# A change to a kernel

A Trainium2 kernel in Tile for eight cores. Each change is traced through the code before it is run; then its result is given, and at the end why.

## The inputs

From the reference program:

~~~python
D_MODEL = 1024
BATCH = 1
SEQ = 1024
DEPTH = 1
GRID_W = 64
CTX_LEN = 256
SSD_HEADS = 16
SSD_HEAD_DIM = 64
SSD_INNER = SSD_HEADS * SSD_HEAD_DIM
SSD_GROUPS = 2
SSD_STATE = 128
SSD_CONV = 5
SSD_CHUNK = 128
SSD_XBC = SSD_INNER + 2 * SSD_GROUPS * SSD_STATE
SSD_COLS = SSD_XBC + 2 * SSD_HEADS
FFT_GROUPS = 4
FFT_GROUP_DIM = 128
FFT_WIDTH = FFT_GROUPS * FFT_GROUP_DIM
GMLP_GROUPS = 4
GMLP_GROUP_DIM = 128
GMLP_WIDTH = GMLP_GROUPS * GMLP_GROUP_DIM
GMLP_CHUNK = 128
N_BRANCH = 3
D_FF = 2816
FFN_CONV = 3
EPS = 1e-6
OFF_DT = SSD_XBC
OFF_Z = SSD_COLS
OFF_FFT = OFF_Z + SSD_INNER
OFF_GMLP = OFF_FFT + FFT_WIDTH
OFF_GATE = OFF_GMLP + 2 * GMLP_WIDTH
IN_COLS = OFF_GATE + N_BRANCH * D_MODEL
IN_SPLIT = (OFF_DT, OFF_Z, OFF_FFT, OFF_GMLP, OFF_GATE)
kernel_name = "hybrid_ssd_fnet_gmlp_convffn_dit"
_first_inputs = setup_float32
_narrow_inputs = setup_float32
~~~

The reference program's inputs, by name, type and shape, before any split over the cores:

~~~text
x: bfloat16 [1, 1024, 1024]
c: bfloat16 [1, 1024]
ctx: bfloat16 [1, 256, 1024]
c_ctx: bfloat16 [1024]
w_mod: bfloat16 [1, 1024, 6144]
b_mod: bfloat16 [1, 6144]
norm1_w: bfloat16 [1, 1024]
w_in: bfloat16 [1, 1024, 7200]
ssd_conv_w: bfloat16 [1, 5, 1536]
ssd_conv_b: bfloat16 [1, 1536]
ssd_a_log: bfloat16 [1, 2, 16]
ssd_dt_bias: bfloat16 [1, 2, 16]
ssd_d: bfloat16 [1, 16]
ssd_norm_w: bfloat16 [1, 1024]
gmlp_w_s: bfloat16 [1, 4, 128, 128]
gmlp_b_s: bfloat16 [1, 4, 128]
w_ssd_o: bfloat16 [1, 1024, 1024]
w_fft_o: bfloat16 [1, 512, 1024]
w_gmlp_o: bfloat16 [1, 512, 1024]
w_out: bfloat16 [1, 1024, 1024]
norm2_w: bfloat16 [1, 1024]
ffn_w_up: bfloat16 [1, 1024, 5632]
ffn_conv_w: bfloat16 [1, 3, 5632]
ffn_conv_b: bfloat16 [1, 5632]
ffn_w_down: bfloat16 [1, 2816, 1024]
final_norm_w: bfloat16 [1024]
~~~

## The kernel

This version passes the check below.

~~~python
import math
import numpy as np
import ml_dtypes
from concourse import mybir
import concourse.bass as bass
AF = mybir.ActivationFunctionType
OP = mybir.AluOpType
BF = mybir.dt.bfloat16
F32 = mybir.dt.float32
EPS = 1e-6
RG = [list(range(8))]
def input_shard_spec():
    return {}
def _consts():
    i = np.arange(128)
    k, q = i[:, None], i[None, :]
    ident = (k == q)
    cst = np.concatenate([ident, k <= q, k >= q, np.ones((128, 128)), k > q, k < q], axis=1)
    ang = 2 * np.pi * np.outer(i, i) / 128.0
    s = 1.0 / math.sqrt(128.0)
    dft = np.stack([np.concatenate([np.cos(ang[:, 64 * h:64 * h + 64]), np.sin(ang[:, 64 * h:64 * h + 64])], axis=1)
                    for h in (0, 1, 0, 1, 0, 1, 0, 1)]) * s
    l = np.arange(512).reshape(4, 128)
    kk = np.arange(512)
    seq = np.zeros((128, 4, 2, 2, 512), np.float64)
    for par in range(2):
        a = 2 * np.pi * ((l[:, :, None] * (2 * kk + par)[None, None, :]) % 1024) / 1024.0
        seq[:, :, par, 0, :] = np.cos(a).transpose(1, 0, 2) / 32.0
        seq[:, :, par, 1, :] = -np.sin(a).transpose(1, 0, 2) / 32.0
    b = ml_dtypes.bfloat16
    return cst.astype(np.float32).astype(b), dft.astype(b), seq.reshape(128, 8192).astype(b)
def kernel(tc, ins, outs):
    nc = tc.nc
    V, A, G, T, SY = nc.vector, nc.scalar, nc.gpsimd, nc.tensor, nc.sync
    DEP = mybir.DependencyInfo(mybir.DependencyClass.Sync, mybir.DependencyReason.DATA)
    def gate(load, after):
        if after is not None:
            tc.add_manual_dep(load.ins, after.ins.name, DEP, reason="pace")
        return load
    cst_np, dft_np, seq_np = _consts()
    cst_d = nc.inline_tensor(cst_np, name="cst_tab")
    dft_d = nc.inline_tensor(dft_np, name="dft_tab")
    seq_d = nc.inline_tensor(seq_np, name="seq_tab")
    pid = SY.partition_id()
    pida = A.partition_id()
    def mm(out, lhsT, rhs, start, stop):
        return T.matmul(out, lhsT, rhs, start=start, stop=stop)
    with tc.sbuf_pool(name="P", bufs=1) as P, tc.psum_pool(name="PS", bufs=1) as PP:
        def ps(shape, dt=F32):
            return PP.tile(shape, dt, tag="ps", name="ps", bufs=5)
        def pj(shape, dt=F32):
            return PP.tile(shape, dt, tag="pj", name="pj", bufs=3)
        w_in = ins["w_in"][0].rearrange("(k p) c -> p k c", p=128)
        cst = P.tile([128, 6, 128], BF, name="cst")
        x_own = P.tile([128, 1024], BF, name="x_own")
        grecv = P.tile([128, 8, 384], BF, name="grecv")
        fgrecv = [P.tile([128, 8, 64], BF, name="fgrecv%d" % h) for h in range(2)]
        yrecv = P.tile([128, 8, 130], BF, name="yrecv")
        prmA = P.tile([128, 56], F32, name="prmA")
        prm = P.tile([128, 40], F32, name="prm")
        fcp = P.tile([128, 4, 44], F32, name="fcp")
        ab = P.tile([128, 2, 512], F32, name="ab")
        A2 = P.tile([128, 8], F32, name="A2")
        SH2 = P.tile([128, 8], F32, name="SH2")
        g12b = P.tile([128, 2, 1024], BF, name="g12b")
        fnwb = P.tile([128, 1024], BF, name="fnwb")
        ident = cst[:, 0, :]
        mh = P.tile([128, 2], F32, name="mh")
        V.memset(mh[:], -0.5)
        def rsq(ap):
            G.tensor_tensor(ap, ap, mh[:ap.shape[0], 0:ap.shape[1]], OP.pow)
        WA = P.tile([128, 8, 1024], BF, tag="WA", name="wssd")
        WB = P.tile([128, 8, 1024], BF, tag="WB", name="wfg")
        WC = P.tile([128, 8, 1024], BF, tag="WC", name="wout")
        hlT = P.tile([128, 8, 1280], BF, tag="K20b", name="hlT")
        xq = [P.tile([128, 4, 1024], BF, tag="K20a%d" % h, name="xq%d" % h) for h in range(2)]
        xq.append(P.tile([128, 2, 1024], BF, tag="K10", name="xq2"))
        wmod1 = P.tile([128, 8, 256], BF, tag="K4", name="wmod1")
        w_tok = P.tile([128, 8, 768], BF, tag="K12b", name="w_tok")
        S_ctx = tc.sbuf_pool(name="S", bufs=1)
        S = S_ctx.__enter__()
        pre = S.tile([128, 1], F32, name="pre")
        A.activation(pre[:], mh[:, 0:1], AF.Silu)
        grp = pid // 4
        g4 = pid // 2
        offs = [pid * 128, 1024 + grp * 128, 1280 + grp * 128]
        cv = S.tile([128, 2, 8], BF, name="cv")
        A.dma_start(out=cv[:, 0, :], in_=ins["c"][0].rearrange("(p k) -> p k", p=128))
        A.dma_start(out=cv[:, 1, :], in_=ins["c_ctx"].rearrange("(p k) -> p k", p=128))
        cstr = cst_d[:, :].rearrange("p (a b) -> p a b", a=6)
        A.dma_start(out=cst[:, 0, :], in_=cstr[:, 0, :])
        prowA = S.tile([56, 128], BF, name="prowA")
        A.dma_start(out=prowA[0:8, :], in_=ins["norm1_w"][0].rearrange("(a b) -> a b", b=128))
        A.dma_start(out=prowA[8:56, :], in_=ins["b_mod"][0].rearrange("(a b) -> a b", b=128))
        wm = ins["w_mod"][0].rearrange("(p k) c -> p k c", p=128)
        xv = ins["x"][0].rearrange("(q c p) f -> q p c f", q=2, p=128)
        SY.dma_start(out=xq[0][:, 0:2, :], in_=xv[0, :, 0:2, :])
        SY.dma_start(out=xq[0][:, 2:4, :], in_=xv[0, :, 2:4, :])
        SY.dma_start(out=wmod1[:], in_=wm[:, :, bass.ds(pid * 256, 256)])
        SY.dma_start(out=xq[1][:, 0:2, :], in_=xv[1, :, 0:2, :])
        SY.dma_start(out=xq[1][:, 2:4, :], in_=xv[1, :, 2:4, :])
        sc = S.tile([128, 8, 2], BF, name="silc")
        A.activation(sc[:].rearrange("p k v -> p v k"), cv[:], AF.Silu)
        sm1i = S.tile([128, 4], F32, name="sm1i")
        sm1 = S.tile([128, 16, 2], F32, name="sm1")
        pm = ps([128, 4])
        for t in range(2):
            for k in range(8):
                mm(pm[:, 2 * t:2 * t + 2], wmod1[:, k, t * 128:(t + 1) * 128], sc[:, k, :], k == 0, k == 7)
        first = V.tensor_copy(sm1i[:], pm[:])
        gate(SY.dma_start(out=xq[2][:], in_=ins["ctx"][0].rearrange("(c p) f -> p c f", p=128)), first)
        w_dt = S.tile([128, 8, 2, 2], BF, name="w_dt")
        for d in range(2):
            SY.dma_start(out=w_dt[:, :, d, :], in_=w_in[:, :, bass.ds(1536 + 16 * d + pid * 2, 2)])
        w_xbc = P.tile([128, 8, 3, 128], BF, tag="wx", name="w_xbc")
        for j in (2, 0, 1):
            SY.dma_start(out=w_xbc[:, :, j, :], in_=w_in[:, :, bass.ds(offs[j], 128)])
        prow = S.tile([40, 128], BF, name="prow")
        SY.dma_start(out=prow[0:8, :], in_=ins["norm2_w"][0].rearrange("(a b) -> a b", b=128))
        SY.dma_start(out=prow[8:16, :], in_=ins["ssd_norm_w"][0].rearrange("(a b) -> a b", b=128))
        cw = ins["ssd_conv_w"][0]
        cbv = ins["ssd_conv_b"]
        for j in (2, 0, 1):
            SY.dma_start(out=prow[16 + 5 * j:21 + 5 * j, :], in_=cw[:, bass.ds(offs[j], 128)])
            SY.dma_start(out=prow[31 + j:32 + j, :], in_=cbv[:, bass.ds(offs[j], 128)])
        SY.dma_start(out=prow[34:35, :], in_=ins["gmlp_b_s"][0][bass.ds(g4, 1), :])
        hc = S.tile([128, 10], BF, name="hc")
        SY.dma_start(out=hc[:, 0:4].rearrange("p (a b) -> p a b", a=2),
                     in_=ins["ssd_dt_bias"][0][:, bass.ds(pid * 2, 2)].partition_broadcast(128))
        SY.dma_start(out=hc[:, 4:8].rearrange("p (a b) -> p a b", a=2),
                     in_=ins["ssd_a_log"][0][:, bass.ds(pid * 2, 2)].partition_broadcast(128))
        SY.dma_start(out=hc[:, 8:10], in_=ins["ssd_d"][0][bass.ds(pid * 2, 2)].partition_broadcast(128))
        SY.dma_start(out=cst[:, 1:6, :], in_=cstr[:, 1:6, :])
        w_f = S.tile([128, 8, 128], BF, name="w_f")
        SY.dma_start(out=w_f[:], in_=w_in[:, :, bass.ds(2592 + g4 * 128, 128)])
        dftc = S.tile([128, 128], BF, name="dftc")
        SY.dma_start(out=dftc[:], in_=dft_d[bass.ds(pid, 1), :, :].rearrange("a p c -> (a p) c"))
        SY.dma_start(out=w_tok[:, :, 0:128], in_=w_in[:, :, bass.ds(1568 + pid * 128, 128)])
        SY.dma_start(out=w_tok[:, :, 128:192], in_=w_in[:, :, bass.ds(3104 + pid * 64, 64)])
        SY.dma_start(out=w_tok[:, :, 192:256], in_=w_in[:, :, bass.ds(3616 + pid * 64, 64)])
        SY.dma_start(out=w_tok[:, :, 384:768], in_=w_in[:, :, bass.ds(4128 + pid * 384, 384)])
        with tc.collective(replica_groups=RG, shared_outs=[sm1[:]], sems=1) as cc:
            inc = cc.remote_dma_broadcast_einops(sm1[:].rearrange("p (r t) v -> p r (t v)", r=8), sm1i[:],
                                                 remote_sem=cc.sems[0], repeat="R p f -> S p R f")
            cc.wait_inc(cc.sems[0], inc, acquire=[sm1[:]])
        ptp = pj([128, 56], BF)
        T.transpose(ptp[:], prowA[:], ident[:56, :56])
        V.tensor_copy(prmA[:], ptp[:])
        NW1, BM = 0, 8
        mod1 = S.tile([128, 16, 2], F32, name="mod1")
        A1 = S.tile([128, 8, 2], F32, name="A1")
        with tc.high_priority():
            V.tensor_tensor(mod1[:], sm1[:], prmA[:, BM:BM + 16].unsqueeze(2).to_broadcast([128, 16, 2]), OP.add)
            V.scalar_tensor_tensor(A1[:], mod1[:, 8:16, :], 1.0,
                                   prmA[:, NW1:NW1 + 8].unsqueeze(2).to_broadcast([128, 8, 2]), OP.add, OP.mult)
        ss = S.tile([128, 10], F32, name="ss")
        dgr = S.tile([128, 10, 128], BF, tag="dg", name="dgr")
        def stats(p2):
            for c in (2 * p2, 2 * p2 + 1):
                xc = xq[c // 4][:, c % 4, :]
                if c not in (1, 3, 5):
                    sq = S.tile([128, 1024], BF, tag="sq", name="sq")
                    A.activation(sq[:], xc, AF.Square, accum_out=ss[:, c:c + 1])
                else:
                    sq = S.tile([128, 1024], BF, tag="sqd", name="sqd")
                    V.tensor_tensor_reduce(sq[:], xc, xc, 1.0, 0.0, OP.mult, OP.add, ss[:, c:c + 1])
            sp = ss[:, 2 * p2:2 * p2 + 2]
            V.tensor_scalar(sp, sp, 1.0 / 1024, EPS, OP.mult, OP.add)
            rsq(sp)
            for c in (2 * p2, 2 * p2 + 1):
                V.tensor_scalar(dgr[:, c, :], ident, ss[:, c:c + 1], None, OP.mult)
        for q in range(2):
            stats(2 * q)
            stats(2 * q + 1)
            banks = [(pj if k % 8 in (1, 3, 5) else ps)([128, 4, 128]) for k in range(8)]
            for c in range(4):
                for k in range(8):
                    mm(banks[k][:, c, :], xq[q][:, c, k * 128:(k + 1) * 128], dgr[:, 4 * q + c, :], True, True)
            for k in range(8):
                o = hlT[:, k, q * 512:(q + 1) * 512].rearrange("p (c t) -> p c t", c=4)
                if k % 2 == 0:
                    A.activation(o, banks[k][:], AF.Identity, bias=mod1[:, k, 0:1], scale=A1[:, k, 0:1])
                else:
                    V.tensor_scalar(o, banks[k][:], A1[:, k, 0:1], mod1[:, k, 0:1], OP.mult, OP.add)
        stats(4)
        for k2 in range(4):
            bank = (ps, pj)[k2 % 2]([128, 2, 2, 128])
            for q in range(2):
                for c in range(2):
                    k = 2 * k2 + q
                    mm(bank[:, q, c, :], xq[2][:, c, k * 128:(k + 1) * 128], dgr[:, 8 + c, :], True, True)
            for q in range(2):
                k = 2 * k2 + q
                o = hlT[:, k, 1024:1280].rearrange("p (c t) -> p c t", c=2)
                if k2 % 2 == 0:
                    last_ev = A.activation(o, bank[:, q], AF.Identity, bias=mod1[:, k, 1:2], scale=A1[:, k, 1:2])
                else:
                    V.tensor_scalar(o, bank[:, q], A1[:, k, 1:2], mod1[:, k, 1:2], OP.mult, OP.add)
        ptp2 = ps([128, 40], BF)
        T.transpose(ptp2[:, 0:35], prow[0:35, :], ident[:35, :35])
        V.tensor_copy(prm[:, 0:35], ptp2[:, 0:35])
        NW2, SNW, CW, CB, BS = 0, 8, 16, 31, 34
        dg = S.tile([128, 2, 5, 128], BF, tag="dg", name="dg")
        for j in range(2):
            for t in range(5):
                V.tensor_scalar(dg[:, j, t, :], ident, prm[:, CW + 5 * j + t:CW + 5 * j + t + 1], None, OP.mult)
        wmod2 = P.tile([128, 8, 512], BF, tag="K10", name="wmod2")
        SY.dma_start(out=x_own[:], in_=ins["x"][0][bass.ds(pid * 128, 128), :])
        gate(SY.dma_start(out=wmod2[:], in_=wm[:, :, bass.ds(2048 + pid * 512, 512)]), None)
        seqA = [P.tile([128, 2, 2, 2, 512], BF, tag="K20a%d" % h, name="seq%d" % h) for h in range(2)]
        for h in range(2):
            SY.dma_start(out=seqA[h][:], in_=seq_d[:, 4096 * h:4096 * h + 4096].rearrange(
                "p (c a b k) -> p c a b k", c=2, a=2, b=2))
        wsr = S.tile([128, 128], BF, name="wsr")
        gate(SY.dma_start(out=wsr[:], in_=ins["gmlp_w_s"][0][bass.ds(g4, 1), :, :].rearrange("a q s -> (a q) s")), None)
        frow = [S.tile([88, 128], BF, name="frow%d" % i) for i in range(2)]
        fw = ins["ffn_conv_w"][0].rearrange("j (a b) -> j a b", b=128)
        for j in range(3):
            gate(SY.dma_start(out=frow[j // 2][44 * (j % 2):44 * (j % 2) + 44, :], in_=fw[j]), None)
        gate(SY.dma_start(out=frow[1][44:88, :], in_=ins["ffn_conv_b"][0].rearrange("(a b) -> a b", b=128)), None)
        gate(SY.dma_start(out=fnwb[:], in_=ins["final_norm_w"][:].partition_broadcast(128)), None)
        for h in range(2):
            gate(SY.dma_start(out=WB[:, 4 * h:4 * h + 4, :], in_=ins[("w_fft_o", "w_gmlp_o")[h]][0].rearrange("(k p) c -> p k c", p=128)), None)
        for h in range(2):
            gate(SY.dma_start(out=WA[:, 4 * h:4 * h + 4, :], in_=ins["w_ssd_o"][0].rearrange("(k p) c -> p k c", p=128)[:, 4 * h:4 * h + 4, :]), None)
        for h in range(2):
            gate(SY.dma_start(out=WC[:, 4 * h:4 * h + 4, :], in_=ins["w_out"][0].rearrange("(k p) c -> p k c", p=128)[:, 4 * h:4 * h + 4, :]), None)
        cT = [S.tile([128, 1284], BF, name="cT%d" % j) for j in range(3)]
        def off(c):
            return c * 128 if c < 8 else 1028 + (c - 8) * 128
        for j in (2, 0, 1):
            raw = S.tile([128, 1288], BF, tag="raw", name="raw", bufs=2)
            V.memset(raw[:, 0:2], 0.0)
            V.memset(raw[:, 1026:1030], 0.0)
            V.memset(raw[:, 1286:1288], 0.0)
            for n3, (t0, n, o) in enumerate(((0, 512, 2), (512, 512, 514), (1024, 256, 1030))):
                pr = pj([128, 512])
                for k in range(8):
                    mm(pr[:, :n], w_xbc[:, k, j, :], hlT[:, k, t0:t0 + n], k == 0, k == 7)
                if n3 == 0:
                    V.tensor_copy(raw[:, o:o + n], pr[:, :n])
                else:
                    A.copy(raw[:, o:o + n], pr[:, :n])
            if j == 2:
                pdt = ps([128, 10, 4])
                for c in range(10):
                    for k in range(8):
                        mm(pdt[:, c, :], hlT[:, k, c * 128:(c + 1) * 128], w_dt[:, k, :, :].rearrange("p a b -> p (a b)"), k == 0, k == 7)
            cb = prm[:, CB + j:CB + j + 1]
            if j == 2:
                acc = S.tile([128, 1284], F32, tag="acc", name="acc")
                V.tensor_scalar(acc[:], raw[:, 0:1284], prm[:, CW + 5 * j:CW + 5 * j + 1], cb, OP.mult, OP.add)
                for t in range(1, 5):
                    V.scalar_tensor_tensor(acc[:], raw[:, t:t + 1284], prm[:, CW + 5 * j + t:CW + 5 * j + t + 1], acc[:],
                                           OP.mult, OP.add)
                A.activation(cT[j][:], acc[:], AF.Silu)
            else:
                for (t0, n) in ((0, 512), (512, 512), (1028, 256)):
                    pc = ps([128, 512])
                    for t in range(5):
                        mm(pc[:, :n], dg[:, j, t, :], raw[:, t0 + t:t0 + t + n], t == 0, t == 4)
                    A.activation(cT[j][:, t0:t0 + n], pc[:, :n], AF.Silu, bias=cb)
        xT, BT, CT = cT
        w_fT = S.tile([128, 8, 128], BF, tag="w_fT", name="w_fT")
        pf = pj([128, 8, 128], BF)
        for k in range(8):
            T.transpose(pf[:, k, :], w_f[:, k, :], ident)
        A.copy(w_fT[:], pf[:])
        for h in range(2):
            pw = pj([128, 4, 128])
            for k in range(4):
                mm(pw[:, k, :], w_fT[:, 4 * h + k, :], dftc[:], True, True)
            A.copy(w_tok[:, 4 * h:4 * h + 4, 256:384], pw[:])
        hcf = S.tile([128, 10], F32, name="hcf")
        V.tensor_copy(hcf[:], hc[:])
        eal = S.tile([128, 4], F32, name="eal")
        gate(A.activation(eal[:], hcf[:, 4:8], AF.Exp), last_ev)
        dtv = S.tile([128, 10, 4], F32, name="dtv")
        V.tensor_tensor(dtv[:], pdt[:], hcf[:, 0:4].unsqueeze(1).to_broadcast([128, 10, 4]), OP.add)
        dte = S.tile([128, 10, 4], F32, name="dte")
        A.activation(dte[:], dtv[:], AF.Abs)
        A.activation(dte[:], dte[:], AF.Exp, scale=-1.0)
        A.activation(dte[:], dte[:], AF.Ln, bias=1.0)
        dt = S.tile([128, 10, 4], F32, name="dt")
        V.scalar_tensor_tensor(dt[:], dtv[:], 0.0, dte[:], OP.max, OP.add)
        la = S.tile([128, 10, 4], F32, name="la")
        V.scalar_tensor_tensor(la[:], dt[:], -1.0, eal[:].unsqueeze(1).to_broadcast([128, 10, 4]), OP.mult, OP.mult)
        lhl = S.tile([128, 2, 40], BF, name="lhl")
        laf = la[:].rearrange("p c j -> p (c j)")
        V.tensor_copy(lhl[:, 0, :], laf)
        V.tensor_tensor(lhl[:, 1, :], laf, lhl[:, 0, :], OP.subtract)
        pcum = ps([128, 5, 40])
        for kd in range(5):
            for b in range(2):
                mm(pcum[:, kd, :], cst[:, kd + 1, :], lhl[:, b, :], b == 0, b == 1)
        E = S.tile([128, 5, 10, 4], F32, name="E")
        A.activation(E[:].rearrange("p a c j -> p a (c j)"), pcum[:], AF.Exp)
        Ein = S.tile([128, 8, 4], F32, name="Ein")
        V.tensor_copy(Ein[:, :, 0:2], E[:, 0, 0:8, 0:2])
        V.tensor_copy(Ein[:, :, 2:4], E[:, 1, 0:8, 2:4])
        idD = S.tile([128, 2, 128], BF, name="idD")
        for h in range(2):
            V.tensor_scalar(idD[:, h, :], ident, hcf[:, 8 + h:9 + h], None, OP.mult)
        sm2i = S.tile([128, 8], F32, name="sm2i")
        sm2 = S.tile([128, 32, 2], F32, name="sm2")
        pm2 = pj([128, 8])
        for t in range(4):
            for k in range(8):
                mm(pm2[:, 2 * t:2 * t + 2], wmod2[:, k, t * 128:(t + 1) * 128], sc[:, k, :], k == 0, k == 7)
        V.tensor_copy(sm2i[:], pm2[:])
        with tc.collective(replica_groups=RG, shared_outs=[sm2[:]], sems=1) as cc:
            inc = cc.remote_dma_broadcast_einops(sm2[:].rearrange("p (r t) v -> p r (t v)", r=8), sm2i[:],
                                                 remote_sem=cc.sems[0], repeat="R p f -> S p R f")
            cc.wait_inc(cc.sems[0], inc, acquire=[sm2[:]])
        x_tok = S.tile([128, 10, 128], BF, tag="raw", bufs=2, name="x_tok")
        B_tok = S.tile([128, 10, 128], BF, tag="raw", bufs=2, name="B_tok")
        for src, dst in ((xT, x_tok), (BT, B_tok)):
            for (c0, n) in ((0, 8), (8, 2)):
                pt = ps([128, 8, 128], BF)
                for c in range(n):
                    T.transpose(pt[:, c, :], src[:, off(c0 + c):off(c0 + c) + 128], ident)
                V.tensor_copy(dst[:, c0:c0 + n, :], pt[:, 0:n, :])
        xdt = P.tile([128, 8, 4, 64], BF, tag="K10", name="xdt")
        xw = S.tile([128, 10, 4, 64], BF, name="xw")
        wE = S.tile([128, 10, 4], F32, name="wE")
        for d in range(2):
            V.tensor_tensor(wE[:, :, 2 * d:2 * d + 2], E[:, 3 + d, :, 2 * d:2 * d + 2], dt[:, :, 2 * d:2 * d + 2], OP.mult)
        xt4 = x_tok[:].rearrange("p c (h e) -> p c h e", h=2)
        for d in range(2):
            V.tensor_tensor(xw[:, :, 2 * d:2 * d + 2, :], xt4,
                            wE[:, :, 2 * d:2 * d + 2].unsqueeze(3).to_broadcast([128, 10, 2, 64]), OP.mult)
        for d in range(2):
            G.tensor_tensor(xdt[:, :, 2 * d:2 * d + 2, :], xt4[:, 0:8],
                            dt[:, 0:8, 2 * d:2 * d + 2].unsqueeze(3).to_broadcast([128, 8, 2, 64]), OP.mult)
        st = S.tile([128, 10, 4, 64], BF, tag="acc", name="st")
        for c2 in range(5):
            pst = ps([128, 2, 256])
            for q in range(2):
                c = 2 * c2 + q
                mm(pst[:, q, :], B_tok[:, c, :], xw[:, c, :, :].rearrange("p a e -> p (a e)"), True, True)
            A.copy(st[:, 2 * c2:2 * c2 + 2, :, :].rearrange("p c a e -> p c (a e)"), pst[:])
        prev = P.tile([128, 8, 4, 64], BF, tag="K4", name="prev")
        for d, eng, order in ((0, V, [8, 9] + list(range(8))), (1, G, [9, 8] + list(range(7, -1, -1)))):
            cur = None
            for n, c in enumerate(order):
                if c < 8:
                    A.copy(prev[:, c, 2 * d:2 * d + 2, :], cur[:])
                if n == 9:
                    break
                nxt = S.tile([128, 2, 64], F32, tag="S%d" % d, name="Sst", bufs=2)
                if n == 0:
                    eng.tensor_copy(nxt[:], st[:, c, 2 * d:2 * d + 2, :])
                elif d == 0:
                    for h in range(2):
                        eng.scalar_tensor_tensor(nxt[:, h, :], cur[:, h, :], E[:, 2, c, 2 * d + h:2 * d + h + 1],
                                                 st[:, c, 2 * d + h, :], OP.mult, OP.add)
                else:
                    eng.tensor_tensor(nxt[:], cur[:], E[:, 2, c, 2 * d:2 * d + 2].unsqueeze(2).to_broadcast([128, 2, 64]), OP.mult)
                    eng.tensor_tensor(nxt[:], nxt[:], st[:, c, 2 * d:2 * d + 2, :], OP.add)
                cur = nxt
        sz = S.tile([128, 8, 128], BF, name="sz")
        uv = S.tile([128, 8, 128], BF, tag="sqd", name="uv")
        Pt = S.tile([128, 8, 128], BF, tag="sq", name="Pt")
        tokmm = []
        for c in range(8):
            pa = pj([128, 384])
            for k in range(8):
                i = mm(pa[:], hlT[:, k, c * 128:(c + 1) * 128], w_tok[:, k, 0:384], k == 0, k == 7)
            tokmm.append(i)
            tz = S.tile([128, 2, 128], F32, tag="tz", name="tz", bufs=2)
            x2 = S.tile([128, 128], F32, tag="x2", name="x2", bufs=2)
            A.copy(Pt[:, c, :], pa[:, 256:384])
            A.activation(tz[:, 0, :], pa[:, 0:128], AF.Tanh, scale=0.5)
            A.activation(x2[:], pa[:, 128:256], AF.Square, scale=math.sqrt(0.044715))
            V.scalar_tensor_tensor(x2[:], x2[:], 1.0, pa[:, 128:256], OP.add, OP.mult)
            A.activation(tz[:, 1, :], x2[:], AF.Tanh, scale=math.sqrt(2 / math.pi))
            V.scalar_tensor_tensor(sz[:, c, :], tz[:, 0, :], 1.0, pa[:, 0:128], OP.add, OP.mult)
            V.scalar_tensor_tensor(uv[:, c, :], tz[:, 1, :], 1.0, pa[:, 128:256], OP.add, OP.mult)
        gsend = P.tile([128, 8, 384], BF, tag="wx", name="gsend")
        gmm = []
        def gate_unit(u):
            j, n = u % 3, u // 3
            pg = pj([128, 512])
            for k in range(8):
                mm(pg[:], w_tok[:, k, 384 + j * 128:384 + (j + 1) * 128], hlT[:, k, n * 512:(n + 1) * 512], k == 0, k == 7)
            A.activation(gsend[:, 4 * n:4 * n + 4, j * 128:(j + 1) * 128], pg[:].rearrange("p (c t) -> p c t", c=4),
                         AF.Tanh, scale=0.5)
        gate_unit(0)
        gate_unit(1)
        mod2 = S.tile([128, 32], F32, name="mod2")
        V.tensor_tensor(mod2[:], sm2[:, :, 0], prmA[:, BM + 16:BM + 48], OP.add)
        V.scalar_tensor_tensor(A2[:], mod2[:, 16:24], 1.0, prm[:, NW2:NW2 + 8], OP.add, OP.mult)
        V.tensor_copy(SH2[:], mod2[:, 8:16])
        for gi, t0 in ((0, 0), (1, 24)):
            for h in range(2):
                gb = S.tile([128, 4, 128], BF, tag="gb", name="gb", bufs=2)
                G.tensor_copy(gb[:], mod2[:, t0 + 4 * h:t0 + 4 * h + 4].unsqueeze(2).to_broadcast([128, 4, 128]))
                pg = pj([128, 4, 128])
                for k in range(4):
                    mm(pg[:, k, :], gb[:, k, :], ident, True, True)
                A.mul(g12b[:, gi, h * 512:(h + 1) * 512], pg[:].rearrange("p a b -> p (a b)"), (0.5, 1.0)[gi])
        for i in range(2):
            pfr = pj([128, 88], BF)
            T.transpose(pfr[:], frow[i][:], ident[:88, :88])
            V.tensor_copy(fcp[:, 2 * i:2 * i + 2, :], pfr[:].rearrange("p (a b) -> p a b", a=2))
        for k in range(8):
            V.tensor_tensor(WC[:, k, :], WC[:, k, :], g12b[:, 0, :], OP.mult)
        ysend = P.tile([128, 8, 130], BF, name="ysend")
        yssq = S.tile([128, 8], F32, name="yssq")
        for c in range(8):
            R = S.tile([128, 2, 2, 128], BF, tag="R", name="R", bufs=3)
            for d in range(2):
                for h in range(2):
                    V.tensor_scalar(R[:, d, h, :], cst[:, 1 + d, :], la[:, c, 2 * d + h:2 * d + h + 1], None, OP.mult)
            pd = ps([128, 2, 256])
            for d in range(2):
                mm(pd[:, d, :], cst[:, 4 + d, :], R[:, d, :, :].rearrange("p h q -> p (h q)"), True, True)
            L = S.tile([128, 2, 2, 128], BF, tag="L", name="L", bufs=3)
            A.activation(L[:].rearrange("p d h q -> p d (h q)"), pd[:], AF.Exp)
            pcb = ps([128, 128])
            o = off(c)
            mm(pcb[:], BT[:, o:o + 128], CT[:, o:o + 128], True, True)
            cbm = S.tile([128, 2, 128], BF, tag="cbm", name="cbm", bufs=2)
            V.tensor_tensor(cbm[:], pcb[:].unsqueeze(1).to_broadcast([128, 2, 128]), cst[:, 1:3, :], OP.mult)
            for h in range(2):
                V.tensor_tensor(L[:, :, h, :], L[:, :, h, :], cbm[:], OP.mult)
            py = ps([128, 384])
            for h in range(2):
                yh = py[:, 64 * h:64 * h + 64]
                mm(yh, idD[:, h, :], x_tok[:, c, 64 * h:64 * h + 64], True, False)
                for d in range(2):
                    mm(yh, L[:, d, h, :], xdt[:, c, 2 * d + h, :], False, d == 1)
            mm(py[:, 128:384], CT[:, o:o + 128], prev[:, c, :, :].rearrange("p a e -> p (a e)"), True, True)
            yo = S.tile([128, 4, 64], F32, tag="yo", name="yo", bufs=2)
            V.tensor_tensor(yo[:], py[:, 128:384].rearrange("p (a e) -> p a e", a=4),
                            Ein[:, c, :].unsqueeze(2).to_broadcast([128, 4, 64]), OP.mult)
            yy = S.tile([128, 128], F32, tag="yy", name="yy", bufs=2)
            V.tensor_tensor(yy[:], yo[:, 0:2, :].rearrange("p a e -> p (a e)"), yo[:, 2:4, :].rearrange("p a e -> p (a e)"), OP.add)
            V.tensor_tensor(yy[:], yy[:], py[:, 0:128], OP.add)
            V.tensor_tensor(ysend[:, c, 0:128], yy[:], sz[:, c, :], OP.mult)
            last_y = A.activation(yy[:], ysend[:, c, 0:128], AF.Square, accum_out=yssq[:, c:c + 1])
            if c in (0, 1, 3, 5):
                gate_unit(2 + (c + 1) // 2)
        V.tensor_copy(ysend[:, :, 128], yssq[:])
        V.tensor_tensor(ysend[:, :, 129], yssq[:], ysend[:, :, 128], OP.subtract)
        fgsend = [S.tile([128, 8, 64], BF, name="fgsend%d" % h) for h in range(2)]
        wsT = S.tile([128, 128], BF, name="wsT")
        pws = pj([128, 128], BF)
        T.transpose(pws[:], wsr[:], ident)
        A.mul(wsT[:], pws[:], 0.25)
        bs = S.tile([128, 1], F32, name="bs")
        V.tensor_scalar(bs[:], prm[:, BS:BS + 1], 0.5, None, OP.mult)
        psg = pj([128, 8, 64])
        mm(psg[:], wsT[:], uv[:, :, 64:128], True, True)
        V.scalar_tensor_tensor(fgsend[1][:], psg[:], bs[:], uv[:, :, 0:64], OP.add, OP.mult)
        Pf = S.tile([128, 2, 4, 128], BF, tag="w_fT", name="Pf")
        V.tensor_tensor(Pf[:, 0, :, :], Pt[:, 0:4, :], Pt[:, 4:8, :], OP.add)
        V.tensor_tensor(Pf[:, 1, :, :], Pt[:, 0:4, :], Pt[:, 4:8, :], OP.subtract)
        yfT = S.tile([64, 512, 2], BF, name="yfT")
        for par in range(2):
            pfy = pj([64, 512])
            n = 0
            for c in range(4):
                for b in range(2):
                    mm(pfy[:], Pf[:, par, c, 64 * b:64 * b + 64], seqA[c // 2][:, c % 2, par, b, :], n == 0, n == 7)
                    n += 1
            A.copy(yfT[:, :, par], pfy[:])
        ptf = pj([128, 8, 64], BF)
        yfv = yfT[:].rearrange("p a b -> p (a b)")
        for c in range(8):
            T.transpose(ptf[:, c, :], yfv[:, c * 128:(c + 1) * 128], ident[:64, :64])
        V.tensor_copy(fgsend[0][:], ptf[:])
        with tc.collective(replica_groups=RG, shared_outs=[grecv[:], yrecv[:], fgrecv[0][:], fgrecv[1][:]], sems=4) as cc:
            legs = [(gsend, grecv), (ysend, yrecv), (fgsend[1], fgrecv[1]), (fgsend[0], fgrecv[0])]
            incs = [cc.remote_dma_broadcast_einops(dst[:], src[:].rearrange("p s f -> p (s f)"),
                                                   remote_sem=sem, rearrange="R p (S f) -> S p R f")
                    for (src, dst), sem in zip(legs, cc.sems)]
            for (_, dst), sem, inc in zip(legs, cc.sems, incs):
                cc.wait_inc(sem, inc, acquire=[dst[:]])
        yss = P.tile([128, 2], F32, name="yss")
        got_y = V.reduce_sum(yss[:], yrecv[:].rearrange("p (g r) f -> p g r f", g=2)[:, :, :, 128:130], axis=mybir.AxisListType.XY)
        wu = ins["ffn_w_up"][0].rearrange("(k p) (s i c) -> p k s i c", p=128, s=2, c=256)
        wup = [None] * 11
        def load_up(i, view, after):
            wup[i] = view
            for s in range(2):
                gate(SY.dma_start(out=view[:, :, s, :], in_=wu[:, :, s, i, :]), after)
        for n, (tag, cnt) in enumerate((("K20a0", 1), ("K20a1", 1), ("K20b", 2), ("K12b", 1), ("K10", 1))):
            t = P.tile([128, cnt, 8, 2, 256], BF, tag=tag, name="wupk%d" % n)
            for q in range(cnt):
                i = [0, 1, 2, 4, 5][n] + q
                load_up(i, t[:, q], got_y)
        S_ctx.__exit__(None, None, None)
        with tc.sbuf_pool(name="M", bufs=1, reuse_waits="tile") as M:
            for i in range(6, 11):
                t = M.tile([128, 8, 2, 256], BF, tag="wm", bufs=3, name="wupm%d" % i)
                load_up(i, t[:], got_y)
            yn = M.tile([128, 1024], BF, tag="yn", name="yn")
            V.tensor_scalar(yss[:], yss[:], 1.0 / 2048, EPS, OP.mult, OP.add)
            rsq(yss[:])
            for g in range(2):
                V.tensor_scalar(yn[:, g * 512:(g + 1) * 512].rearrange("p (r f) -> p r f", r=4),
                                yrecv[:, 4 * g:4 * g + 4, 0:128], yss[:, g:g + 1], 0.5, OP.mult, OP.mult)
            yT = M.tile([128, 8, 128], BF, name="yT")
            for g in range(2):
                pty = ps([128, 4, 128], BF)
                for t in range(4):
                    T.transpose(pty[:, t, :], yn[:, (4 * g + t) * 128:(4 * g + t + 1) * 128], ident)
                V.tensor_tensor(yT[:, 4 * g:4 * g + 4, :], pty[:],
                                prm[:, SNW + 4 * g:SNW + 4 * g + 4].unsqueeze(2).to_broadcast([128, 4, 128]), OP.mult)
            gfl = grecv[:].rearrange("p r f -> p (r f)")
            tb = M.tile([128, 2, 512], F32, name="tb")
            t0 = M.tile([128, 2, 512], F32, name="t0")
            mT = M.tile([128, 8, 128], BF, name="mT")
            def branch(b, w, src, nk, dst):
                for h in range(2):
                    pb = ps([128, 4, 128])
                    for o in range(4):
                        for t in range(nk):
                            mm(pb[:, o, :], w[:, t, (4 * h + o) * 128:(4 * h + o + 1) * 128], src[:, t, :], t == 0, t == nk - 1)
                    g0 = b * 1024 + h * 512
                    V.scalar_tensor_tensor(dst[:, h, :], gfl[:, g0:g0 + 512], 1.0, pb[:].rearrange("p a b -> p (a b)"),
                                           OP.add, OP.mult)
            branch(0, WA, yT, 8, t0)
            fT = P.tile([128, 8, 128], BF, name="fT")
            for b in (1, 0):
                ptm = ps([128, 4, 128], BF)
                for t in range(4):
                    T.transpose(ptm[:, t, :], fgrecv[b][:, 2 * t:2 * t + 2, :].rearrange("p a b -> p (a b)"), ident)
                A.copy(fT[:, 4 * b:4 * b + 4, :], ptm[:])
                branch(1 + b, WB[:, 4 * b:4 * b + 4], fT[:, 4 * b:4 * b + 4], 4, (ab, tb)[b])
                if b == 1:
                    for h in range(2):
                        G.tensor_tensor(t0[:, h, :], t0[:, h, :], tb[:, h, :], OP.add)
            for h in range(2):
                V.tensor_tensor(mT[:, 4 * h:4 * h + 4, :].rearrange("p a b -> p (a b)"), t0[:, h, :], ab[:, h, :], OP.add)
            xr = M.tile([128, 1024], F32, name="xr")
            x2sq = M.tile([128, 1024], BF, tag="yn", name="x2sq")
            s2 = M.tile([128, 2], F32, name="s2")
            for h in range(2):
                hs = slice(h * 512, (h + 1) * 512)
                po = ps([128, 512])
                for t in range(8):
                    mm(po[:], mT[:, t, :], WC[:, t, hs], t == 0, t == 7)
                V.tensor_tensor(xr[:, hs], po[:], x_own[:, hs], OP.add)
                A.activation(x2sq[:, hs], xr[:, hs], AF.Square, accum_out=s2[:, h:h + 1])
            r2 = M.tile([128, 1], F32, name="r2")
            pre2 = M.tile([128, 1], F32, name="pre2")
            A.activation(pre2[:], s2[:, 0:1], AF.Silu)
            hot = ps([128, 512])
            for i in range(14):
                mm(hot[:], mT[:, 0, :], WC[:, 0, 0:512], True, True)
            V.tensor_tensor(r2[:], s2[:, 0:1], s2[:, 1:2], OP.add)
            V.tensor_scalar(r2[:], r2[:], 1.0 / 1024, EPS, OP.mult, OP.add)
            rsq(r2[:])
            xn2 = M.tile([128, 1024], BF, name="xn2")
            for h in range(2):
                V.tensor_scalar(xn2[:, h * 512:(h + 1) * 512], xr[:, h * 512:(h + 1) * 512], r2[:], None, OP.mult)
            h2T = M.tile([128, 8, 128], BF, name="h2T")
            pths = [ps([128, 4, 128], BF) for _ in range(2)]
            for t in range(8):
                pth = pths[t % 2][:, t // 2:t // 2 + 1, :]
                T.transpose(pth[:, 0, :], xn2[:, t * 128:(t + 1) * 128], ident)
            for t in range(8):
                pth = pths[t % 2][:, t // 2:t // 2 + 1, :]
                if t % 2 == 0:
                    V.tensor_scalar(h2T[:, t, :], pth[:, 0, :], A2[:, t:t + 1], SH2[:, t:t + 1], OP.mult, OP.add)
                else:
                    A.activation(h2T[:, t, :], pth[:, 0, :], AF.Identity, bias=SH2[:, t:t + 1], scale=A2[:, t:t + 1])
            wd = ins["ffn_w_down"][0].rearrange("(i p) c -> p i c", p=128)
            wdn = []
            for n, (tag, i0, cnt) in enumerate((("WB", 0, 8), ("WA", 8, 8), ("WC", 16, 6))):
                t = P.tile([128, 8, 1024], BF, tag=tag, name="wdn%d" % n)
                for q in range(0, cnt, 2):
                    SY.dma_start(out=t[:, q:q + 2, :], in_=wd[:, i0 + q:i0 + q + 2, :])
                wdn += [t[:, q, :] for q in range(cnt)]
            gT = M.tile([128, 22, 128], BF, name="gT")
            pdn = [ps([128, 512]) for _ in range(2)]
            def up(i2):
                pu = pj([128, 2, 2, 128])
                for s in range(2):
                    for q in range(2):
                        for k in range(8):
                            mm(pu[:, s, q, :], wup[i2][:, k, s, q * 128:(q + 1) * 128], h2T[:, k, :], k == 0, k == 7)
                ca = M.tile([128, 2, 2, 128], F32, tag="ca", name="ca", bufs=4)
                for s in range(2):
                    for q in range(2):
                        ti = s * 22 + 2 * i2 + q
                        A.activation(ca[:, s, q, :], pu[:, s, q, :], AF.Identity, bias=fcp[:, 3, ti:ti + 1],
                                     scale=fcp[:, 1, ti:ti + 1])
                        cr = ca[:, s, q, :].rearrange("p (r t) -> p r t", r=2)
                        pr = pu[:, s, q, :].rearrange("p (r t) -> p r t", r=2)
                        V.scalar_tensor_tensor(cr[:, :, 1:64], pr[:, :, 0:63], fcp[:, 0, ti:ti + 1], cr[:, :, 1:64],
                                               OP.mult, OP.add)
                        V.scalar_tensor_tensor(cr[:, :, 0:63], pr[:, :, 1:64], fcp[:, 2, ti:ti + 1], cr[:, :, 0:63],
                                               OP.mult, OP.add)
                sa = M.tile([128, 2, 128], F32, tag="sa", name="sa", bufs=2)
                A.activation(sa[:], ca[:, 0, :, :], AF.Silu)
                G.tensor_tensor(gT[:, 2 * i2:2 * i2 + 2, :], sa[:], ca[:, 1, :, :], OP.mult)
            def down(i2):
                for q in range(2):
                    i = 2 * i2 + q
                    for h in range(2):
                        mm(pdn[h][:], gT[:, i, :], wdn[i][:, h * 512:(h + 1) * 512], i == 0, i == 21)
            for i2 in range(11):
                up(i2)
                if i2 >= 6:
                    down(i2 - 6)
            for i2 in range(5, 11):
                down(i2)
            s3 = M.tile([128, 2], F32, name="s3")
            for h in range(2):
                hs = slice(h * 512, (h + 1) * 512)
                V.tensor_tensor(tb[:, h, :], pdn[h][:], g12b[:, 1, hs], OP.mult)
                V.tensor_tensor(xr[:, hs], xr[:, hs], tb[:, h, :], OP.add)
                A.activation(x2sq[:, hs], xr[:, hs], AF.Square, accum_out=s3[:, h:h + 1])
            V.tensor_tensor(r2[:], s3[:, 0:1], s3[:, 1:2], OP.add)
            V.tensor_scalar(r2[:], r2[:], 1.0 / 1024, EPS, OP.mult, OP.add)
            rsq(r2[:])
            fo = M.tile([128, 1024], BF, tag="yn", name="fo")
            fin = [P.tile([128, 8, 512], BF, tag="K20a%d" % h, name="fin%d" % h) for h in range(2)]
            for h in range(2):
                hs = slice(h * 512, (h + 1) * 512)
                V.scalar_tensor_tensor(fo[:, hs], xr[:, hs], r2[:], fnwb[:, hs], OP.mult, OP.mult)
            with tc.collective(replica_groups=RG, shared_outs=[f[:] for f in fin], sems=2) as cc:
                for h in range(2):
                    inc = cc.remote_dma_broadcast_einops(fin[h][:], fo[:, h * 512:(h + 1) * 512],
                                                         remote_sem=cc.sems[h], repeat="R p f -> S p R f")
                for h in range(2):
                    cc.wait_inc(cc.sems[h], inc, acquire=[fin[h][:]])
            ov = outs[0][0].rearrange("(r p) f -> p r f", r=8)
            for h in range(2):
                SY.dma_start(out=ov[:, :, h * 512:(h + 1) * 512], in_=fin[h][:])
~~~

## The check

Each version is built for the chip and then run in the instruction-level simulator with its race detector on. The run must end, and the outputs must be finite and agree with the reference within bounds. A version can fail by a data race, a semaphore race, a deadlock, NaN or inf, wrong values, a read of memory that it has not written, or a refusal by the build. The simulator fills memory that was never written with NaN and refuses most reads of bytes that still belong to an earlier tile. Tile gives a tile its slot at its first write; tiles of one tag take their slots in the order in which the code first writes them, while other ready work may be reordered; a deadlock over slots is found when the kernel is built.

## Change 1, to the kernel above

~~~diff
--- before.py
+++ after.py
@@ -3,6 +3,8 @@
 import ml_dtypes
 from concourse import mybir
 import concourse.bass as bass
+from concourse.libnrt import CoreAddress
+from concourse.replica_groups import get_dma_mask_from_physical, logical_to_physical_core_id
 AF = mybir.ActivationFunctionType
 OP = mybir.AluOpType
 BF = mybir.dt.bfloat16
@@ -623,11 +625,21 @@
                 hs = slice(h * 512, (h + 1) * 512)
                 V.scalar_tensor_tensor(fo[:, hs], xr[:, hs], r2[:], fnwb[:, hs], OP.mult, OP.mult)
             with tc.collective(replica_groups=RG, shared_outs=[f[:] for f in fin], sems=2) as cc:
-                for h in range(2):
-                    inc = cc.remote_dma_broadcast_einops(fin[h][:], fo[:, h * 512:(h + 1) * 512],
-                                                         remote_sem=cc.sems[h], repeat="R p f -> S p R f")
-                for h in range(2):
-                    cc.wait_inc(cc.sems[h], inc, acquire=[fin[h][:]])
+                for arm in tc.SwitchCoreId([mybir.EngineType.Pool]):
+                    r = arm.logical % 8
+                    first_lg = arm.logical - r
+                    root_phys = logical_to_physical_core_id(first_lg, arm.node_id_4)
+                    root = CoreAddress.from_physical(root_phys)
+                    mask = get_dma_mask_from_physical(arm.pa.phys, root_phys)
+                    for h in range(2):
+                        cc.remote_dma(fin[h][:, r, :], fo[:, h * 512:(h + 1) * 512], remote_sem=cc.sems[h],
+                                      pid=root.pnc, routing_id=root.rid, dma_engine_mask=mask)
+                    if r == 0:
+                        total = sum(bin(get_dma_mask_from_physical(
+                            logical_to_physical_core_id(first_lg + q, arm.node_id_4), root_phys)).count("1")
+                            for q in range(8))
+                        for h in range(2):
+                            cc.wait_inc(cc.sems[h], total, acquire=[fin[h][:]])
             ov = outs[0][0].rearrange("(r p) f -> p r f", r=8)
             for h in range(2):
                 SY.dma_start(out=ov[:, :, h * 512:(h + 1) * 512], in_=fin[h][:])
~~~

### Trace

1. The diff, hunk by hunk.
- Imports: `CoreAddress`, `get_dma_mask_from_physical` and `logical_to_physical_core_id` are added. No buffer is touched.
- Final collective: the two `remote_dma_broadcast_einops` calls and the two unconditional `cc.wait_inc` calls are removed. A `tc.SwitchCoreId([mybir.EngineType.Pool])` loop replaces them. Each arm issues two `cc.remote_dma` calls from `fo` halves into `fin[h][:, r, :]`, raising `cc.sems[h]`. Only the arm with `r == 0` has `cc.wait_inc(cc.sems[h], total, acquire=[fin[h][:]])`.
- Unchanged around it: `fin` (tags `K20a0` and `K20a1`, [128, 8, 512] BF), `fo` (tag `yn`), `shared_outs=[f[:] for f in fin]`, `sems=2`, and the two `SY.dma_start(out=ov[...], in_=fin[h][:])`.

2. Shapes of the new operands. `fin[h][:, r, :]` is [128, 512] BF, and `fo[:, h * 512:(h + 1) * 512]` is [128, 512] BF. For h = 0 the source is columns 0 to 511, for h = 1 columns 512 to 1023. For r = 0 the destination row starts at element 0, for r = 4 at 2048, for r = 7 at 3584 and ends at 4096, which is the row's end. Both sides lie in SBUF, take partitions from dim 0 and have the same dtype, so no cast is asked of the DMA. In bounds on every trip.

3. Destinations. `r = arm.logical % 8` and `first_lg = arm.logical - r`. With RG one group of eight, logical 0 gives r 0 and first 0; logical 4 gives r 4 and first 0; logical 7 gives r 7 and first 0. `root_phys` is therefore the same core for all eight arms, and `pid=root.pnc, routing_id=root.rid` name that one core. Eight sources write eight disjoint rows of the root's `fin[h]`. Do two writers overlap? Row r belongs to one core only, so no.

4. Semaphores on the root. Per h, core q uses the mask from `get_dma_mask_from_physical(phys(q), root_phys)`. The root's `total` sums `count("1")` of the same call for q = 0 to 7. If each engine named in a mask raises the semaphore once, `sems[h]` climbs exactly to `total`. The helper and the increment rule of `cc.remote_dma` are not printed, so the unit per engine cannot be confirmed. The sum is formed from the very arguments used to send, and h = 0 and h = 1 use separate semaphores, so a part of one half cannot meet the wait for the other. The Trainium skill's DMA page says an intermediate count does not show which bytes landed; waiting for the full sum respects that. No mixed count is visible.

5. Could the root wait for ever? The root arm issues its own two sends before waiting, and the other arms have no wait on anything from the root beyond the handshake that `tc.collective` makes for `shared_outs`. All eight cores pass through the switch. No cycle shows in the printed lines.

6. The source side. `fo` is written by `V.scalar_tensor_tensor(fo[:, hs], ...)` for both halves before the collective is entered. Tile orders the read after the Vector write in the same way whatever engine issues it. `fo` is not rewritten afterwards, so no later write overtakes the send.

7. Who writes `fin` on core 0? Rows 0 to 7, each half, come from the eight cores, and `acquire=[fin[h][:]]` follows. The output DMAs then read complete rows: `ov[:, 0, 0:512]` holds core 0's tokens, `ov[:, 7, 512:1024]` core 7's. The root's output is as before.

8. Who writes `fin` on core 4? In the old code `repeat="R p f -> S p R f"` delivered every core's half to every core, and each core waited. Now core 4's arm issues
`cc.remote_dma(fin[h][:, r, :], ...)` with `pid=root.pnc`, so row 4 of the root's tile is written, not of its own. Other arms also target the root. No printed instruction writes a byte of core 4's `fin[0]` or `fin[1]`, its own row 4 included. The same holds for cores 1 to 3 and 5 to 7.

9. Does core 4 read it? The lines after the collective stand outside the switch and outside any `r == 0` test:
`SY.dma_start(out=ov[:, :, h * 512:(h + 1) * 512], in_=fin[h][:])`. Each core runs both, so core 4 reads 128 x 8 x 512 elements twice.

10. What lies in those bytes? Tag `K20a0` with `bufs=1` held `xq0`, then `seq0`, then `wupk0`, then `fin0`. `wupk0` is 1 x 8 x 2 x 256 = 4096 BF elements, 8192 bytes per partition; `fin0` is 8 x 512 = 4096 elements, also 8192 bytes. So all of `fin0` on core 4 covers the bytes last filled by `load_up` with up-projection weights of block 0. `K20a1` and `wupk1` are alike, with block 1. The read finds another tile's data, whole and finite, or memory marked unwritten if releasing clears it.

11. Does anything close this? A declaration in `shared_outs` makes the tile a target but moves no bytes. The `acquire` is reached only for r = 0. Whether `cc.remote_dma` is booked by the builder as a local write of `fin` is not printed; such a booking would satisfy slot order at build time, but would still put nothing into core 4's memory. The simulator refuses a read of bytes that still belong to an earlier tile, so the output DMA on cores 1 to 7 meets that rule.

12. If that read were let through, cores 1 to 7 would store weights into their `outs[0]`. Those outputs would be wrong values where all cores' outputs are compared, and harmless if only the root's is compared. Which outputs are compared is not printed.

13. Weighing. Shapes, source order and the root's count hold in the printed lines. The certain fault is that seven of eight cores read `fin` without any write to it, on every schedule, at the last DMAs. Finite but wrong output is the second possibility, and a pass remains only if the stale read is not noticed and the root alone is compared. The forecast is a read of memory that still holds another tile's data.

Verdict before the run: it reads memory that it has not written, or goes out of bounds (chance of passing: 27 in 100).

### Result

The version read memory that it had not written, or went out of bounds.

~~~text
concourse.bass_interp.WorkerFailure: Worker process crashed during simulation: 5 (exit code 1), 6 (exit code 1), 7 (exit code 1)
Worker 5 raised RuntimeError: Attempt to read data for sbuf tensor fin0_2336 (id: 233) accessed memory that's potentially conflicting with
- wupk0_1443 (line 491, id: 182)
(The other workers' errors are in this exception's `raised`, and on stderr.)
~~~

## Trying a fix

Steps 8 to 11 found this fault: on workers 5, 6 and 7 the unguarded output DMA reads `fin0_2336`, whose slot still belongs to `wupk0_1443`. Only the root's tile is filled, so a repair must confine the read of both halves to the root.

~~~diff
--- before.py
+++ after.py
@@ -642,4 +642,6 @@
                             cc.wait_inc(cc.sems[h], total, acquire=[fin[h][:]])
             ov = outs[0][0].rearrange("(r p) f -> p r f", r=8)
-            for h in range(2):
-                SY.dma_start(out=ov[:, :, h * 512:(h + 1) * 512], in_=fin[h][:])
+            for arm in tc.SwitchCoreId([mybir.EngineType.SP]):
+                if arm.logical % 8 == 0:
+                    for h in range(2):
+                        SY.dma_start(out=ov[:, :, h * 512:(h + 1) * 512], in_=fin[h][:])
~~~

Cores 1 to 7 no longer read `fin[0]` or `fin[1]`. The root's reads come after the first switch's join and wait for the largest announced count, which is its own `total`. The new risk is that cores 1 to 7 write no output: if the check compares every core's output, the first fault hid that one. A second switch on SP may also be refused by the build. A pass is slightly more likely than not. Chance of passing: 56 in 100.

The patched version passed the check.

The run confirms that the check accepts output stored by the root alone and a second switch on SP; it was not run on a chip. The patch cures the fault and keeps the gather, giving up the stores on cores 1 to 7. "on workers 5, 6 and 7": the message names the pair for worker 5 only. "must confine" is too strong: sending every row to every core would also fill `fin`, but undo the gather.

## Why change 1 failed

The deciding rule, refusal of bytes that belong to an earlier tile, is the check's and the message's. Before the change the broadcast wrote every row of `fin` on every core, and each core's output DMA waited for its own count, so the reads were safe on all eight.

The `wait_inc` does not protect cores 1 to 7 after the change: the join pads their count up to the root's, so their wait is met with nothing received.

By the code, seven cores of a chip would store up-projection weights as their output; the check does not need those outputs. Not run.

The trace in hindsight. Steps 8 to 10 decided it. The message confirms the pair of tiles, not their sizes.

Step 5 is false in "the root arm issues its own two sends before waiting": `cc.wait_inc` executes nothing by default; the later reads and writes of `fin` wait. Step 11's "The `acquire` is reached only for r = 0" leaves out the join, through which the reads after the switch depend on that count on every core.

Step 4 rested on helpers left out; the failing run does not test `total`, but the patched version keeps it and passes. Step 10's doubt, stale data or unwritten memory, is settled: another tile's data. Step 12's doubt, which outputs are compared, is settled only so far: the patched version stores on the root alone and the check accepts that.

To carry over. When a broadcast to all cores becomes a gather to one root, check that each core's later reads of the gathered tile cover only bytes that this core has written or received. On the other cores nothing fills the gathered rows, so those bytes hold an earlier tile, or nothing where they were never written. Confining the reads to the root is one way to keep this rule.
